# # Transformer layers with memory attention, feed-forward and final RMS norm

A Trainium2 kernel in Tile, and a series of changes to it. Each change is traced through the code, then its result is given.

The kernel keeps the 256 rows of the residual in `x_sb` and takes them through layers of attention and memory attention and, at the end, a feed-forward part and a final norm. `product` streams weight blocks by DMA, splits each into a high and a low float32r part, and accumulates three matmuls per k-step into `accp` banks. `to_klayout` turns activations with TensorE transposes and splits them the same way, while attention runs as generators that `pump` advances between the matmuls of a product. Row norms come from `Stats`, which collects sums of squares per 512-column block and takes a reciprocal square root on VectorE with an integer estimate and Newton steps. Tile orders readers after writers and reuses the slots of each tag; `tc.issue_after` adds issue-order edges.

## The inputs

The reference program's inputs, by name, type and shape:

~~~text
x: float32 [1, 256, 2048]
mem: float32 [1, 256, 2048]
norm_g: float32 [2, 2048]
w_in: float32 [2, 2048, 7168]
conv_w: float32 [2, 3, 768]
conv_b: float32 [2, 768]
diff_q_norm_g: float32 [2, 64]
diff_k_norm_g: float32 [2, 64]
lambda_q1: float32 [2, 64]
lambda_k1: float32 [2, 64]
lambda_q2: float32 [2, 64]
lambda_k2: float32 [2, 64]
diff_head_norm_g: float32 [2, 128]
mem_norm_g: float32 [2, 2048]
w_mem_kv: float32 [2, 2048, 1024]
mem_q_norm_g: float32 [2, 128]
mem_k_norm_g: float32 [2, 128]
w_out: float32 [2, 2048, 2048]
mem_2: float32 [1, 256, 2048]
positions_2: int32 [1, 256]
g_mix_2: float32 [1, 2048]
w_in_2: float32 [1, 2048, 9808]
g_cq_2: float32 [1, 512]
w_uq_2: float32 [1, 512, 1024]
w_iq_2: float32 [1, 512, 1024]
w_dsa_o_2: float32 [1, 1024, 2048]
w_moba_o_2: float32 [1, 1024, 2048]
w_out_2: float32 [1, 2048, 2048]
g_mem_q_2: float32 [1, 2048]
g_mem_kv_2: float32 [1, 2048]
w_mem_q_2: float32 [1, 2048, 512]
w_mem_kv_2: float32 [1, 2048, 1024]
w_mem_o_2: float32 [1, 512, 2048]
g_ff_2: float32 [1, 2048]
w_ff1_2: float32 [1, 2048, 8192]
w_ff2_2: float32 [1, 8192, 2048]
g_final_2: float32 [2048]
~~~

## The kernel

This version passes the check below. Parts that the changes do not touch are left out, as marked.

~~~python
import math
from contextlib import ExitStack
import concourse.bass as bass
import concourse.tile as tile
from concourse import mybir
from concourse.masks import make_identity
from concourse._compat import with_exitstack
F32 = mybir.dt.float32
F32R = mybir.dt.float32r
I32 = mybir.dt.int32
AF = mybir.ActivationFunctionType
ALU = mybir.AluOpType
AX = mybir.AxisListType
P = 128
S = 256
D = 2048
EPS = 1e-6
NEG = -1e30
TOPK = 64
ROPE_THETA = 500000.0
PSUM = bass.MemoryType.PSUM
@with_exitstack
# ... lines 23 to 29 left out
):
    nc = tc.nc
    V, A, T, G = nc.vector, nc.scalar, nc.tensor, nc.gpsimd
    cst = ctx.enter_context(tc.tile_pool(name="cst", bufs=1))
    klp = ctx.enter_context(tc.tile_pool(name="klp", bufs=1))
    wrp = ctx.enter_context(tc.tile_pool(name="wrp", bufs=4))
    wsp = ctx.enter_context(tc.tile_pool(name="wsp", bufs=3))
    scr = ctx.enter_context(tc.tile_pool(name="scr", bufs=2))
    tny = ctx.enter_context(tc.tile_pool(name="tny", bufs=4))
    accp = ctx.enter_context(tc.tile_pool(name="accp", bufs=4, space=PSUM))
    trp = ctx.enter_context(tc.tile_pool(name="trp", bufs=2, space=PSUM))
    scp = ctx.enter_context(tc.tile_pool(name="scp", bufs=2, space=PSUM))
    def rows(ap, r0, nr, c0, n):
        return ap[r0:r0 + nr, c0:c0 + n].rearrange("(k p) n -> p k n", p=P)
    x_sb = cst.tile([P, 2, D], F32, name="x_sb")
    st0 = scr.tile([32, P], F32, name="st0", tag="pT")
    nc.sync.dma_start(st0, norm_g.rearrange("l (k p) -> (l k) p", p=P))
    warm = cst.tile([P, 1], F32, name="warm")
    G.memset(warm, 0.0)
    A.activation(warm, warm, AF.Exp)
    ident = cst.tile([P, P], F32, name="ident")
    make_identity(nc, ident)
    cols = cst.tile([P, 192], F32, name="cols")
    tr = trp.tile([P, 512], F32, name="tr", tag="tr")
    T.transpose(tr[:, 0:32], st0, ident[0:32, 0:32])
    first_gains = V.tensor_copy(cols[:, 0:32], tr[:, 0:32])
    def col(i):
        return cols[:, i:i + 1]
    C_NORM, C_MEM, C_MIX, C_MEMQ, C_MEMKV, C_FF = 0, 32, 64, 80, 96, 112
    C_CW, C_CB, C_CQ, C_DH, C_MQ, C_MK, C_DQ, C_DK = 128, 164, 176, 180, 182, 184, 186, 188
    def rsqrt(dst, src, n, mul):
        v = tny.tile([P, 24], F32, name="rs_v", tag="rs_v")[:, 0:n]
        i = tny.tile([P, 24], I32, name="rs_i", tag="rs_i")[:, 0:n]
        y = tny.tile([P, 24], I32, name="rs_y", tag="rs_y")[:, 0:n]
        w = tny.tile([P, 24], F32, name="rs_w", tag="rs_w")[:, 0:n]
        V.tensor_scalar(v, src, mul, EPS, op0=ALU.mult, op1=ALU.add)
        V.tensor_scalar(i, v.bitcast(I32), 1, None, op0=ALU.logical_shift_right)
        V.tensor_scalar(y, i, -1, 0x5f3759df, op0=ALU.mult, op1=ALU.add)
        yf = y.bitcast(F32)
        for it in range(4):
            V.scalar_tensor_tensor(w, yf, -0.5, yf, op0=ALU.mult, op1=ALU.mult)
            V.tensor_tensor(w, w, v, op=ALU.mult)
            V.scalar_tensor_tensor(dst if it == 3 else yf, w, 1.5, yf, op0=ALU.add, op1=ALU.mult)
    background, delayed, newest = [], [], [None, None]
    def later(n, fn):
        delayed.append([n, fn])
    def settle():
        while delayed:
            delayed.pop(0)[1]()
    def pump():
        for d in delayed:
            d[0] -= 1
        with tc.issue_after(newest[0]):
            while delayed and delayed[0][0] <= 0:
                delayed.pop(0)[1]()
            while background:
                try:
                    next(background[0])
                    break
                except StopIteration:
                    background.pop(0)
    def drain():
        while background:
            try:
                next(background[0])
            except StopIteration:
                background.pop(0)
    def finish():
        settle()
        drain()
    class KLayout:
        def __init__(self, slot):
            self.slot, self.g = slot, {}
        def group(self, g):
            if g not in self.g:
                self.g[g] = (klp.tile([P, 4, S], F32R, name=f"{self.slot}{g}h", tag=f"{self.slot}{g}h"),
                             klp.tile([P, 4, S], F32R, name=f"{self.slot}{g}l", tag=f"{self.slot}{g}l"))
            return self.g[g]
        def __call__(self, k):
            h, l = self.group(k // 4)
            return h[:, k % 4, :], l[:, k % 4, :]
    def split(dst, src, gain=None):
        h, l = dst
        if gain is None:
            newest[1] = A.activation(h, src, AF.Copy).ins
            V.tensor_tensor(l, src, h.bitcast(F32), op=ALU.subtract)
        else:
            newest[1] = A.activation(h, src, AF.Copy, scale=gain).ins
            V.scalar_tensor_tensor(l, src, gain, h.bitcast(F32), op0=ALU.mult, op1=ALU.subtract)
    def to_klayout(kl, k0, nk, src, gain0=None):
        for j0 in range(0, nk, 2):
            nj = min(2, nk - j0)
            tr = trp.tile([P, 2, S], F32, name="tr", tag="tr")
# ... lines 123 to 126 left out
            if gain0 is None and k % 4 + nj <= 4:
                h, l = kl.group(k // 4)
                split((h[:, k % 4:k % 4 + nj, :], l[:, k % 4:k % 4 + nj, :]), tr[:, 0:nj, :])
            else:
                for j in range(nj):
                    split(kl(k + j), tr[:, j, :], None if gain0 is None else col(gain0 + j0 + j))
    def weights(src, k0, nk, c0, n, hl=None):
        raw = wrp.tile([P, 2, 512], F32, name="raw", tag="raw")
        hi, lo = hl or [wsp.tile([P, 2, 512], F32R, name=a, tag=a) for a in ("hi", "lo")]
        nc.sync.dma_start(raw[:, 0:nk, 0:n], rows(src, k0 * P, nk * P, c0, n))
        A.activation(hi[:, 0:nk, 0:n], raw[:, 0:nk, 0:n], AF.Copy)
        V.tensor_tensor(lo[:, 0:nk, 0:n], raw[:, 0:nk, 0:n], hi[:, 0:nk, 0:n].bitcast(F32),
                        op=ALU.subtract)
        return hi, lo
    def product(src, c0, n, kl, ks, kw0=0, ahead=None):
        acc = [accp.tile([P, 512], F32, name="acc", tag="acc") for _ in range(2)]
        for i in range(0, len(ks), 2):
            if ahead is not None:
                ahead(i)
            hi, lo = weights(src, ks[i] - kw0, 2, c0, n)
            for j in range(2):
                xh, xl = kl(ks[i + j])
                first, last = i + j == 0, i + j == len(ks) - 1
                for t in range(2):
                    ts = slice(t * P, (t + 1) * P)
                    o = acc[t][:, 0:n]
                    T.matmul(o, xh[:, ts], hi[:, j, 0:n], start=first, stop=False)
                    T.matmul(o, xh[:, ts], lo[:, j, 0:n], start=False, stop=False)
                    newest[0] = T.matmul(o, xl[:, ts], hi[:, j, 0:n], start=False, stop=last).ins
            pump()
        return [a[:, 0:n] for a in acc]
    ALL = list(range(16))
    def sq_tile():
        return scr.tile([P, 2, 512], F32, name="sq", tag="sq", bufs=1)
    class Stats:
        def __init__(self, name):
            self.ss = tny.tile([P, 2, 4], F32, name=f"ss_{name}", tag="ss")
            self.r = cst.tile([P, 2], F32, name=f"r_{name}")
            self.hr = cst.tile([P, 2], F32, name=f"hr_{name}")
        def add(self, t, c, src):
            A.activation(sq_tile()[:, t, :], src, AF.Square, accum_out=self.ss[:, t, c:c + 1])
        def done(self, d=D):
            tot = tny.tile([P, 2], F32, name="tot", tag="tot")
            V.tensor_reduce(tot, self.ss, op=ALU.add, axis=AX.X)
            rsqrt(self.r, tot, 2, 1.0 / d)
            V.tensor_scalar(self.hr, self.r, 0.5, None, op0=ALU.mult)
        def done_one(self, t, d=D):
            s = tny.tile([P, 24], F32, name="one", tag="rs_v")
            i = tny.tile([P, 24], I32, name="one_i", tag="rs_i")
            V.tensor_reduce(s[:, 0:1], self.ss[:, t, 0:3], op=ALU.add, axis=AX.X)
            V.tensor_scalar(s[:, 0:1], s[:, 0:1], 1.0 / d, EPS, op0=ALU.mult, op1=ALU.add)
            v = s[:, 1:2]
            V.tensor_scalar(v, self.ss[:, t, 3:4], 1.0 / d, s[:, 0:1], op0=ALU.mult, op1=ALU.add)
            V.tensor_scalar(i[:, 0:1], v.bitcast(I32), 1, None, op0=ALU.logical_shift_right)
            V.tensor_scalar(i[:, 1:2], i[:, 0:1], -1, 0x5f3759df, op0=ALU.mult, op1=ALU.add)
            V.tensor_scalar(s[:, 2:3], v, 0.25, None, op0=ALU.mult)
            V.tensor_scalar(s[:, 3:4], v, 1.0 / 16, None, op0=ALU.mult)
            V.tensor_scalar(s[:, 4:5], v, 1.0 / 64, None, op0=ALU.mult)
            y, w = i[:, 1:2].bitcast(F32), s[:, 5:6]
            for k in range(4):
                V.scalar_tensor_tensor(w, y, s[:, k + 1:k + 2], y, op0=ALU.mult, op1=ALU.mult)
                V.scalar_tensor_tensor(y, w, -3.0, y, op0=ALU.add, op1=ALU.mult)
            V.tensor_scalar(self.at(t), y, 1.0 / 16, None, op0=ALU.mult)
        def at(self, t):
            return self.r[:, t:t + 1]
        def half(self, t):
            return self.hr[:, t:t + 1]
    def memory_parts(name, src, kl, gain0, stats):
        for c in range(4):
            part = scr.tile([P, 2, 512], F32, name=f"mem_{name}", tag="tok")
            nc.sync.dma_start(part, rows(src[0], 0, S, c * 512, 512))
            yield
            for t in range(2):
                stats.add(t, c, part[:, t, :])
            to_klayout(kl, 4 * c, 4, lambda t, j: part[:, t, j * P:(j + 1) * P], gain0 + 4 * c)
            yield
        stats.done()
    def residual(w, ks, kl, gain0, slot, stats, half=False, nxt=True):
        new = KLayout(slot) if nxt else None
        for c in range(4):
            ps = product(w, c * 512, 512, kl, ks)
            xs = [x_sb[:, t, c * 512:(c + 1) * 512] for t in range(2)]
            for t in range(2):
                if half:
                    V.scalar_tensor_tensor(xs[t], ps[t], 0.5, xs[t], op0=ALU.mult, op1=ALU.add)
                else:
                    V.tensor_tensor(xs[t], ps[t], xs[t], op=ALU.add)
                stats.add(t, c, xs[t])
            if nxt:
                later(2, lambda c=c, xs=xs: to_klayout(
                    new, 4 * c, 4, lambda t, j: xs[t][:, j * P:(j + 1) * P], gain0 + 4 * c))
        stats.done()
        return new
    def normed_heads(ps, n, hd, r, name):
        nh = n // hd
        q = scr.tile([P, 2, 512], F32, name=name, tag="tok")
        sq = sq_tile()
        for t in range(2):
            A.activation(q[:, t, 0:n], ps[t], AF.Copy, scale=r.at(t))
        A.activation(sq[:, :, 0:n], q[:, :, 0:n], AF.Square)
        ss = tny.tile([P, 16], F32, name="hss", tag="hss")[:, 0:2 * nh]
        rs = tny.tile([P, 16], F32, name="hrs", tag="hrs")[:, 0:2 * nh]
        V.tensor_reduce(ss, sq.rearrange("p t (h d) -> p (t h) d", d=hd), op=ALU.add, axis=AX.X)
        rsqrt(rs, ss, 2 * nh, 1.0 / hd)
        q3 = q.rearrange("p t (h d) -> p (t h) d", d=hd)
        V.tensor_tensor(q3, q3, rs.unsqueeze(2).to_broadcast([P, 2 * nh, hd]), op=ALU.mult)
        return q
    def heads_to(dst, h0, q, nh, gain=None):
        for j0 in range(0, nh, 2):
            nj = min(2, nh - j0)
            tr = trp.tile([P, 2, S], F32, name="tr", tag="tr")
            for j in range(nj):
                for t in range(2):
                    T.transpose(tr[:, j, t * P:(t + 1) * P], q[:, t, (j0 + j) * P:(j0 + j + 1) * P], ident)
            o = dst[:, h0 + j0:h0 + j0 + nj, :]
            if gain is None:
                A.activation(o, tr[:, 0:nj, :], AF.Copy)
            else:
                A.activation(o, tr[:, 0:nj, :], AF.Copy, scale=gain)
    def silu_gate(dst, ps, r, n):
        th = sq_tile()
        for t in range(2):
            A.activation(th[:, t, 0:n], ps[t], AF.Tanh, scale=r.half(t))
            V.scalar_tensor_tensor(dst[t], th[:, t, 0:n], 1.0, ps[t], op0=ALU.add, op1=ALU.mult)
    def probs_T(p, pT):
        tr = trp.tile([P, 4, P], F32, name="tr", tag="tr")
        for t in range(2):
            for k in range(2):
                T.transpose(tr[:, 2 * t + k, :], p[:, t, k * P:(k + 1) * P], ident)
        A.activation(pT, tr, AF.Copy)
    def memory_probs(qT, kT, h, pT, sums):
        sc = P ** -0.5
        ps = scp.tile([P, 2, S], F32, name="sc", tag="sc")
        for t in range(2):
            T.matmul(ps[:, t, :], qT[:, h, t * P:(t + 1) * P], kT[:, h, :], start=True, stop=True)
        mx = tny.tile([P, 2], F32, name="mx", tag="mx")
        V.tensor_reduce(mx, ps, op=ALU.max, axis=AX.X)
        V.tensor_scalar(mx, mx, -sc, None, op0=ALU.mult)
        z = scr.tile([P, 2, S], F32, name="z", tag="z")
        for t in range(2):
            A.activation(z[:, t, :], ps[:, t, :], AF.Exp, scale=sc, bias=mx[:, t:t + 1],
                         accum_out=sums[:, t:t + 1])
        V.reciprocal(sums, sums)
        yield
        yield
        probs_T(z, pT)
        yield
    def memory_attention(qT, kT, v, after):
        sums = tny.tile([P, 4, 2], F32, name="sums", tag="msums", bufs=1)
        for h in range(4):
            pT = scr.tile([P, 4, P], F32, name="pT", tag="pT")
            yield from memory_probs(qT, kT, h, pT, sums[:, h, :])
            po = trp.tile([P, 2, P], F32, name="po", tag="tr")
            for t in range(2):
                for k in range(2):
                    T.matmul(po[:, t, :], pT[:, 2 * t + k, :], v[:, k, h * P:(h + 1) * P],
                             start=k == 0, stop=k == 1)
            after(h, po, sums[:, h, :])
            yield
    kl = KLayout("A")
    r_x = Stats("x0")
    def first_input(i):
        if i % 4:
            return
        cs = slice(i * P, i * P + 512)
        nc.sync.dma_start(x_sb[:, :, cs], rows(x[0], 0, S, i * P, 512))
        to_klayout(kl, i, 4, lambda t, j: x_sb[:, t, (i + j) * P:(i + j + 1) * P], C_NORM + i)
        with tc.issue_after(newest[1]):
            for t in range(2):
                r_x.add(t, i // 4, x_sb[:, t, cs])
    with tc.issue_after(first_gains.ins):
        first_acc = product(w_in[0], 3072, 512, kl, ALL, ahead=first_input)
    r_x.done()
    st1 = scr.tile([96, P], F32, name="st1", tag="z")
    st2 = scr.tile([64, P], F32, name="st2", tag="z")
    for c in range(2):
        nc.sync.dma_start(st2[58:60, c * 64:(c + 1) * 64], diff_q_norm_g)
        nc.sync.dma_start(st2[60:62, c * 64:(c + 1) * 64], diff_k_norm_g)
    nc.sync.dma_start(st2[62:64, :], mem_q_norm_g)
    nc.sync.dma_start(st2[0:36, :], conv_w.rearrange("l w (k p) -> (l w k) p", p=P))
    nc.sync.dma_start(st2[36:48, :], conv_b.rearrange("l (k p) -> (l k) p", p=P))
    nc.sync.dma_start(st2[48:52, :], g_cq_2.rearrange("l (k p) -> (l k) p", p=P))
    nc.sync.dma_start(st2[52:54, :], diff_head_norm_g)
    nc.sync.dma_start(st2[54:56, :], mem_q_norm_g)
    nc.sync.dma_start(st2[56:58, :], mem_k_norm_g)
    nc.sync.dma_start(st1[0:32, :], mem_norm_g.rearrange("l (k p) -> (l k) p", p=P))
    for i, g in enumerate((g_mix_2, g_mem_q_2, g_mem_kv_2, g_ff_2)):
        nc.sync.dma_start(st1[32 + 16 * i:48 + 16 * i, :], g.rearrange("l (k p) -> (l k) p", p=P))
    lamv = scr.tile([P, 4, 2, 64], F32, name="lamv", tag="pT")
    for i, v in enumerate((lambda_q1, lambda_k1, lambda_q2, lambda_k2)):
        nc.sync.dma_start(lamv[:, i], bass.AP(tensor=v.tensor, offset=v.offset,
                                        ap=[[0, P], [64, 2], [1, 64]]))
    pos_i = cst.tile([P, 2], I32, name="pos_i")
    with nc.allow_non_contiguous_dma(reason="256 positions"):
        nc.sync.dma_start(pos_i, positions_2.rearrange("o (t p) -> p (o t)", p=P))
    tr = trp.tile([P, 512], F32, name="tr", tag="tr")
    T.transpose(tr[:, 0:96], st1, ident[0:96, 0:96])
    T.transpose(tr[:, 96:160], st2, ident[0:64, 0:64])
    V.tensor_copy(cols[:, 32:192], tr[:, 0:160])
    prods = cst.tile([P, 8], F32, name="prods")
# ... lines 327 to 331 left out
    inv = cst.tile([P, 16], F32, name="inv")
    for j in range(16):
        G.memset(inv[:, j:j + 1], float(ROPE_THETA ** (-j * (2.0 / 32))))
    halfpi = cst.tile([P, 1], F32, name="halfpi")
    G.memset(halfpi, math.pi / 2)
    pos_f = cst.tile([P, 2], F32, name="pos_f")
    V.tensor_copy(pos_f, pos_i)
    cos32 = cst.tile([P, 2, 32], F32, name="cos32")
    sin32 = cst.tile([P, 2, 32], F32, name="sin32")
    ang = tny.tile([P, 2, 16], F32, name="ang", tag="ang")
    turn = tny.tile([P, 2, 16], F32, name="turn", tag="ang")
    for t in range(2):
        V.tensor_scalar(ang[:, t], inv, pos_f[:, t:t + 1], None, op0=ALU.mult)
    MAGIC = 12582912.0
# ... lines 346 to 360 left out
    cos16 = cst.tile([P, 2, 16], F32, name="cos16")
    sin16 = cst.tile([P, 2, 16], F32, name="sin16")
    V.tensor_copy(cos16, cos32[:, :, 0:32:2])
    V.tensor_copy(sin16, sin32[:, :, 0:32:2])
    lprod = tny.tile([P, 2, 2, 64], F32, name="lprod", tag="lprod", bufs=1)
    V.tensor_tensor(lprod[:, 0], lamv[:, 0], lamv[:, 1], op=ALU.mult)
    V.tensor_tensor(lprod[:, 1], lamv[:, 2], lamv[:, 3], op=ALU.mult)
    lsum = tny.tile([P, 4], F32, name="lsum", tag="lsum")
    V.tensor_reduce(lsum, lprod.rearrange("p a l d -> p (a l) d"), op=ALU.add, axis=AX.X)
    lexp = tny.tile([P, 4], F32, name="lexp", tag="lsum")
    A.activation(lexp, lsum, AF.Exp)
    nlam = cst.tile([P, 2], F32, name="nlam")
# ... lines 373 to 375 left out
    dist = cst.tile([P, 2, S], F32, name="dist")
    dist_n = scr.tile([P, 512], F32, name="dist_n", tag="z")
# ... lines 378 to 380 left out
    causal = cst.tile([P, 384], F32, name="causal")
# ... lines 382 to 386 left out
    def first_layer(l, kl, r_x, p1):
        w = w_in[l]
        qkT = p1.tile([P, 12, S], F32, name="qkT", tag="qkT")
# ... lines 390 to 394 left out
            def turn_qk(i=i, q=q):
                for j in range(0, 4, 2):
                    h = 4 * i + j
                    heads_to(qkT, h, q[:, :, j * P:(j + 2) * P], 2, prods[:, l:l + 1] if h < 6 else None)
# ... lines 399 to 402 left out
        mkT = p1.tile([P, 4, S], F32, name="mkT", tag="mkT")
        mqT = p1.tile([P, 4, S], F32, name="mqT", tag="mqT")
        mv = p1.tile([P, 2, 512], F32, name="mv", tag="mv")
# ... lines 406 to 415 left out
        mg = p1.tile([P, 2, 512], F32, name="mg", tag="mg")
        ps = product(w, 6656, 512, kl, ALL)
        silu_gate([mg[:, t, :] for t in range(2)], ps, r_x, 512)
        def after(h, po, rinv):
            f = tny.tile([P, 2], F32, name="mf", tag="mf")
            V.tensor_tensor(f, rinv, r_x.hr, op=ALU.mult)
            hs = slice(h * P, (h + 1) * P)
            for t in range(2):
                V.scalar_tensor_tensor(mg[:, t, hs], po[:, t, :], f[:, t:t + 1], mg[:, t, hs],
                                       op0=ALU.mult, op1=ALU.mult)
            to_klayout(y, 12 + h, 1, lambda t, j: mg[:, t, hs])
        settle()
        background.append(memory_attention(mqT, mkT, mv, after))
        v = p1.tile([P, 2, 768], F32, name="v", tag="v")
        dg = p1.tile([P, 2, 768], F32, name="dg", tag="dg")
# ... lines 431 to 437 left out
        def diff_attention():
            sums = tny.tile([P, 6, 2, 2], F32, name="sums", tag="sums", bufs=1)
            oss = tny.tile([P, 6, 2], F32, name="oss", tag="oss", bufs=1)
            dflat = dist.rearrange("p t k -> p (t k)")
            for h in range(6):
                z = scr.tile([P, 2, 2, S], F32, name="zd", tag="zd", bufs=1)
                sc = [scp.tile([P, 2, S], F32, name="sc", tag="sc") for _ in range(2)]
# ... lines 445 to 453 left out
                mx = tny.tile([P, 4], F32, name="mx4", tag="mx4")
# ... lines 455 to 461 left out
                cf = tny.tile([P, 2], F32, name="cf", tag="cf")
# ... lines 463 to 469 left out
                pT = scr.tile([P, 4, P], F32, name="pT", tag="pT")
                probs_T(z[:, 0], pT)
                yield
                po = trp.tile([P, 2, P], F32, name="po", tag="tr")
# ... lines 474 to 479 left out
                junk = scr.tile([P, 2, P], F32, name="junk", tag="z")
# ... lines 481 to 483 left out
            f = tny.tile([P, 6, 2], F32, name="f", tag="f")
            r0 = tny.tile([P, 6, 2], F32, name="r0", tag="f")
# ... lines 486 to 500 left out
            for h in range(6):
                hs = slice(h * P, (h + 1) * P)
                tr = trp.tile([P, S], F32, name="tr", tag="tr")
# ... lines 504 to 511 left out
        ax = p1.tile([P, 2, 768], F32, name="ax", tag="ax")
        ab0 = p1.tile([P, 2, 512], F32, name="ab0", tag="mkT")
        ab1 = p1.tile([P, 2, 256], F32, name="ab1", tag="mqT")
        def ab(t, d0, n):
            return ab0[:, t, d0:d0 + n] if d0 < 512 else ab1[:, t, d0 - 512:d0 - 512 + n]
        rb = tny.tile([P, 2], F32, name="rb", tag="rb")
# ... lines 518 to 522 left out
        def conv(c):
            tr = trp.tile([P, 2, S], F32, name="tr", tag="tr")
# ... lines 525 to 528 left out
            u = scr.tile([P, S + 2], F32, name="u", tag="u")
            z = scr.tile([P, S], F32, name="zc", tag="zc")
# ... lines 531 to 568 left out
    with tc.tile_pool(name="p1", bufs=1) as p1:
# ... lines 570 to 572 left out
    p2 = p2ctx.enter_context(tc.tile_pool(name="p2", bufs=1))
    w = w_in_2[0]
    def rope(q, h0, nh, hd, cos, sin):
        rd = 32 if hd == P else 16
        half = rd // 2
        tmp = scr.tile([P, 2, 8, 16], F32, name="rt", tag="z")
# ... lines 579 to 589 left out
    def roped_heads(ps, s0, nh, r, dst, h0):
        q = scr.tile([P, 2, 512], F32, name="rq", tag="tok")
        for t in range(2):
            A.activation(q[:, t, 0:nh * P], ps[t][:, s0:s0 + nh * P], AF.Copy, scale=r.at(t))
        rope(q, 0, nh, P, cos32, sin32)
        later(2, lambda: heads_to(dst, h0, q, nh))
    yk = KLayout("B")
    ps = product(w, 0, 512, kl, ALL)
    cq = scr.tile([P, 2, 512], F32, name="cq", tag="tok")
# ... lines 599 to 607 left out
    qbT = p2.tile([P, 8, S], F32, name="qbT", tag="qbT")
    idx = scr.tile([P, 1024], F32, name="idx", tag="zd", bufs=1)
    kiT, selb, score = idx[:, 0:256], idx[:, 256:640], idx[:, 640:1024]
    wi = p2.tile([P, 2, 16], F32, name="wi", tag="wi")
    ps = product(w, 2560, 336, kl, ALL)
    ki = scr.tile([P, 2, P], F32, name="ki", tag="zc", bufs=2)
# ... lines 614 to 618 left out
    tr = trp.tile([P, 2, P], F32, name="tr", tag="tr")
# ... lines 620 to 626 left out
    kaT = p2.tile([P, 8, S], F32, name="kaT", tag="kaT")
    qaT = p2.tile([P, 8, S], F32, name="qaT", tag="qaT")
    qiT = p2.tile([P, 8, S], F32, name="qiT", tag="vb")
# ... lines 630 to 632 left out
    for i in range(2):
        ps = product(w_iq_2[0], 512 * i, 512, cql, list(range(4)))
        q = scr.tile([P, 2, 512], F32, name="rq", tag="tok")
# ... lines 636 to 639 left out
    KW = ((0, 128), (128, 256))
    def index_scores():
        V.tensor_copy(score, causal)
        for j in range(8):
            for c in range(2):
                hp = slice(64 * c, 64 * c + 64)
                ps = scp.tile([P, 512], F32, name="sc", tag="sc")
                for t, (lo, n) in enumerate(KW):
                    T.matmul(ps[:, lo:lo + n], qiT[hp, j, t * P:(t + 1) * P], kiT[hp, 0:n],
                             start=True, stop=True)
                rl = scr.tile([P, 512], F32, name="rl", tag="z")[:, 0:384]
                A.activation(rl, ps[:, 0:384], AF.Relu)
                for t, (lo, n) in enumerate(KW):
                    V.scalar_tensor_tensor(score[:, lo:lo + n], rl[:, lo:lo + n],
                                           wi[:, t, 2 * j + c:2 * j + c + 1], score[:, lo:lo + n],
                                           op0=ALU.mult, op1=ALU.add)
                yield
        m8 = tny.tile([P, 2, 8], F32, name="m8", tag="m8", bufs=1)
        for _ in range(TOPK // 8):
            for t, (lo, n) in enumerate(KW):
                V.max(out=m8[:, t, :], in_=score[:, lo:lo + n])
                V.match_replace(out=score[:, lo:lo + n], in_to_replace=m8[:, t, :],
                                in_values=score[:, lo:lo + n], imm_value=-3e38)
            yield
        V.tensor_scalar(selb, score, -2e38, NEG, op0=ALU.is_ge, op1=ALU.mult)
# ... lines 665 to 668 left out
    def causal_attention(qT, kT, v, bias, y, k0):
        sc = P ** -0.5
        for h in range(8):
            ps = scp.tile([P, 512], F32, name="sc", tag="sc")
            for t, (lo, n) in enumerate(KW):
                T.matmul(ps[:, lo:lo + n], qT[:, h, t * P:(t + 1) * P], kT[:, h, 0:n], start=True, stop=True)
            z = scr.tile([P, 512], F32, name="z", tag="z")
            V.scalar_tensor_tensor(z[:, 0:384], ps[:, 0:384], sc, bias, op0=ALU.mult, op1=ALU.add)
            yield
            mx = tny.tile([P, 2], F32, name="mx", tag="mx")
            sm = tny.tile([P, 2], F32, name="sm", tag="sm")
            for t, (lo, n) in enumerate(KW):
                V.tensor_reduce(mx[:, t:t + 1], z[:, lo:lo + n], op=ALU.max, axis=AX.X, negate=True)
            for t, (lo, n) in enumerate(KW):
                A.activation(z[:, lo:lo + n], z[:, lo:lo + n], AF.Exp, bias=mx[:, t:t + 1],
                             accum_out=sm[:, t:t + 1])
            V.reciprocal(sm, sm)
            for t, (lo, n) in enumerate(KW):
                V.tensor_scalar(z[:, lo:lo + n], z[:, lo:lo + n], sm[:, t:t + 1], None, op0=ALU.mult)
            yield
            yield
            tr = trp.tile([P, 512], F32, name="tr", tag="tr")
            for j, a in enumerate((0, 128, 256)):
                T.transpose(tr[:, j * P:(j + 1) * P], z[:, a:a + P], ident)
            pT = scr.tile([P, 512], F32, name="pT", tag="pT")
            A.activation(pT[:, 0:384], tr[:, 0:384], AF.Copy)
            yield
            po = trp.tile([P, S], F32, name="po", tag="tr")
            hs = slice(h * P, (h + 1) * P)
            T.matmul(po, v[:, 0, hs], pT[:, 0:256], start=True, stop=False)
            T.matmul(po[:, P:S], v[:, 1, hs], pT[:, 256:384], start=False, stop=True)
            split(y(k0 + h), po)
            yield
# ... lines 702 to 704 left out
    va = p2.tile([P, 2, 1024], F32, name="va", tag="va")
    for i in range(2):
        ps = product(w, 1536 + 512 * i, 512, kl, ALL)
        for t in range(2):
            A.activation(va[:, t, 512 * i:512 * i + 512], ps[t], AF.Copy, scale=r_x.at(t))
    settle()
    background.append(causal_attention(qaT, kaT, va, selb, yk, 0))
    kbT = p2.tile([P, 8, S], F32, name="kbT", tag="kbT")
# ... lines 713 to 715 left out
    vb = p2.tile([P, 2, 1024], F32, name="vb", tag="vb")
    for i in range(2):
        ps = product(w, 4688 + 512 * i, 512, kl, ALL)
        for t in range(2):
            A.activation(vb[:, t, 512 * i:512 * i + 512], ps[t], AF.Copy, scale=r_x.at(t))
    settle()
    background.append(causal_attention(qbT, kbT, vb, causal, yk, 8))
    mg2 = [p2.tile([P, 2, 1024], F32, name=f"mg{i}", tag=("qaT", "kaT")[i]) for i in range(2)]
    def merged(t, c):
        return mg2[c // 2][:, t, (c % 2) * 512:(c % 2) * 512 + 512]
    for c in range(4):
        pg = product(w, 5712 + 512 * c, 512, kl, ALL)
        while len(background) > 1:
            pump()
        py = product(w_dsa_o_2[0], 512 * c, 512, yk, list(range(8)))
        th = sq_tile()
        for t in range(2):
            A.activation(th[:, t, :], pg[t], AF.Tanh, scale=r_x.half(t))
            V.scalar_tensor_tensor(merged(t, c), th[:, t, :], 1.0, py[t], op0=ALU.add, op1=ALU.mult)
    finish()
    ml = KLayout("A")
    def turn_merged(c):
        to_klayout(ml, 4 * c, 4, lambda t, j: merged(t, c)[:, j * P:(j + 1) * P])
    for c in range(4):
# ... lines 740 to 743 left out
        py = product(w_moba_o_2[0], 512 * c, 512, yk, list(range(8, 16)), 8)
        th = sq_tile()
        for t in range(2):
            A.activation(th[:, t, :], pg[t], AF.Tanh, scale=r_x.half(t))
            V.scalar_tensor_tensor(th[:, t, :], th[:, t, :], 1.0, py[t], op0=ALU.add, op1=ALU.mult)
            V.tensor_tensor(merged(t, c), merged(t, c), th[:, t, :], op=ALU.add)
    later(2, lambda: turn_merged(3))
    r_m2 = Stats("hm")
    hm = residual(w_out_2[0], ALL, ml, C_MEMQ, "B", r_m2, half=True)
    r_k2 = Stats("m2")
    mem_l = KLayout("A")
    mqT = p2.tile([P, 4, S], F32, name="mqT2", tag="qbT")
    mkT = p2.tile([P, 4, S], F32, name="mkT2", tag="kbT")
    mv = p2.tile([P, 2, 512], F32, name="mv2", tag="va")
    mp = p2.tile([P, 4, 4, P], F32, name="mp", tag="qaT")
    def plain_heads(ps, r, dst):
        q = scr.tile([P, 2, 512], F32, name="pq", tag="tok")
        for t in range(2):
            A.activation(q[:, t, :], ps[t], AF.Copy, scale=r.at(t))
        later(1, lambda: heads_to(dst, 0, q, 4))
    background.append(memory_parts("b2", mem_2, mem_l, C_MEMKV, r_k2))
    ps = product(w_mem_q_2[0], 0, 512, hm, ALL)
# ... lines 766 to 769 left out
    sums = tny.tile([P, 4, 2], F32, name="sums2", tag="sums", bufs=1)
    def two_heads(h):
        for _ in zip(*[memory_probs(mqT, mkT, i, mp[:, i], sums[:, i, :]) for i in (h, h + 1)]):
            yield
# ... lines 774 to 776 left out
    for t in range(2):
        A.activation(mv[:, t, :], ps[t], AF.Copy, scale=r_k2.at(t))
    finish()
    ym = KLayout("B")
    for h in range(4):
        po = trp.tile([P, 2, P], F32, name="po", tag="tr")
# ... lines 783 to 786 left out
        o = scr.tile([P, 2, P], F32, name="mo", tag="zc")
        for t in range(2):
            V.tensor_scalar(o[:, t, :], po[:, t, :], sums[:, h, t:t + 1], None, op0=ALU.mult)
        to_klayout(ym, h, 1, lambda t, j: o[:, t, :])
    r_f = Stats("hf")
    hf = residual(w_mem_o_2[0], list(range(4)), ym, C_FF, "A", r_f)
    p2ctx.close()
    p3 = ctx.enter_context(tc.tile_pool(name="p3", bufs=1))
    gf = p3.tile([P, D], F32, name="gf", tag="gf")
    A.dma_start(gf, bass.AP(tensor=g_final_2.tensor, offset=g_final_2.offset, ap=[[0, P], [1, D]]))
    r_o = Stats("out")
    last_w = []
    def last_weights():
        kw = KLayout("A")
        for u in range(8):
            if u < 4:
                hl = [a.rearrange("p a n -> p (a n)").rearrange("p (k n) -> p k n", k=2) for a in kw.group(u)]
            else:
                hl = [p3.tile([P, 2, 512], F32R, name=f"w{u}{a}", tag=f"w{u}{a}") for a in "hl"]
            last_w.append(weights(w_ff2_2[0], 48 + 2 * u, 2, 1536, 512, hl))
            yield
    for qu in range(4):
        hid = KLayout("B")
        for c in range(4):
            ps = product(w_ff1_2[0], (4 * qu + c) * 512, 512, hf, ALL)
            r = scr.tile([P, 2, 512], F32, name="r", tag="tok")
            for t in range(2):
                A.activation(r[:, t, :], ps[t], AF.Relu, scale=r_f.at(t))
            A.activation(r, r, AF.Square)
            later(2, lambda c=c, r=r: to_klayout(hid, 4 * c, 4, lambda t, j: r[:, t, j * P:(j + 1) * P]))
        if qu == 3:
            background.append(last_weights())
        for c in range(4 if qu < 3 else 3):
            ps = product(w_ff2_2[0][qu * 2048:(qu + 1) * 2048], 512 * c, 512, hid, ALL)
            for t in range(2):
                xs = x_sb[:, t, c * 512:(c + 1) * 512]
                V.tensor_tensor(xs, ps[t], xs, op=ALU.add)
                if qu == 3:
                    r_o.add(t, c, xs)
                    V.tensor_tensor(xs, xs, gf[:, c * 512:(c + 1) * 512], op=ALU.mult)
    finish()
    for t in range(2):
        acc = accp.tile([P, 512], F32, name="acc", tag="acc")
        ts = slice(t * P, (t + 1) * P)
        for k in range(16):
            (hi, lo), (xh, xl) = last_w[k // 2], hid(k)
            j = k % 2
            T.matmul(acc, xh[:, ts], hi[:, j, :], start=k == 0, stop=False)
            T.matmul(acc, xh[:, ts], lo[:, j, :], start=False, stop=False)
            T.matmul(acc, xl[:, ts], hi[:, j, :], start=False, stop=k == 15)
        xs = x_sb[:, t, 1536:2048]
        V.tensor_tensor(xs, acc, xs, op=ALU.add)
        r_o.add(t, 3, xs)
        r_o.done_one(t)
        for c in range(3):
            cs = slice(c * 512, (c + 1) * 512)
            if c == 1:
                V.tensor_scalar(x_sb[:, t, cs], x_sb[:, t, cs], r_o.at(t), None, op0=ALU.mult)
            else:
                A.activation(x_sb[:, t, cs], x_sb[:, t, cs], AF.Copy, scale=r_o.at(t))
        V.scalar_tensor_tensor(xs, xs, r_o.at(t), gf[:, 1536:2048], op0=ALU.mult, op1=ALU.mult)
        for c in (1, 0):
            cs = slice(c * 1024, (c + 1) * 1024)
            (nc.sync if c else A).dma_start(out[0, t * P:(t + 1) * P, cs], x_sb[:, t, cs])
_INS = [
    "x", "mem", "norm_g", "w_in", "conv_w", "conv_b", "diff_q_norm_g", "diff_k_norm_g",
    "lambda_q1", "lambda_k1", "lambda_q2", "lambda_k2", "diff_head_norm_g", "mem_norm_g",
    "w_mem_kv", "mem_q_norm_g", "mem_k_norm_g", "w_out", "mem_2", "positions_2", "g_mix_2",
    "w_in_2", "g_cq_2", "w_uq_2", "w_iq_2", "w_dsa_o_2", "w_moba_o_2", "w_out_2", "g_mem_q_2",
    "g_mem_kv_2", "w_mem_q_2", "w_mem_kv_2", "w_mem_o_2", "g_ff_2", "w_ff1_2", "w_ff2_2",
    "g_final_2",
]
def kernel(**inputs):
# ... lines 860 to 863 left out
    from concourse.bass_utils import run_bass_kernel_spmd as _run
    nc = _bacc.Bacc("TRN2", target_bir_lowering=False, num_devices=1)
    arrays, args = {}, []
    for name in _INS:
        a = _np.ascontiguousarray(inputs[name])
        arrays[f"in_{name}_dram"] = a
        args.append(nc.dram_tensor(f"in_{name}_dram", a.shape, _mybir.dt.from_np(a.dtype),
                                   kind="ExternalInput").ap())
    o = nc.dram_tensor("out_0_dram", (1, S, D), _mybir.dt.float32, kind="ExternalOutput").ap()
# ... lines 873 to 877 left out
~~~

## The check

Each version is built for the chip and then run in the instruction-level simulator with its race detector on. The run must end, and the outputs must be finite and agree with the reference within bounds. A version can fail by a data race (a PSUM bank conflict among them), a semaphore race, a deadlock, NaN or inf, wrong values, a read of memory that it has not written, or a refusal by the build. The simulator fills memory that was never written with NaN and refuses most reads of bytes that still belong to an earlier tile. Tile gives a tile its slot at its first write; tiles of one tag take their slots in the order in which the code first writes them, while other ready work may be reordered; a deadlock over slots is found when the kernel is built.

## Change 1, to the kernel above

~~~diff
--- before.py
+++ after.py
@@ -159,8 +159,8 @@
     def sq_tile():
         return scr.tile([P, 2, 512], F32, name="sq", tag="sq", bufs=1)
     class Stats:
-        def __init__(self, name):
-            self.ss = tny.tile([P, 2, 4], F32, name=f"ss_{name}", tag="ss")
+        def __init__(self, name, n=4):
+            self.ss = tny.tile([P, 2, n], F32, name=f"ss_{name}", tag=f"ss{n}", bufs=4 if n == 4 else 1)
             self.r = cst.tile([P, 2], F32, name=f"r_{name}")
             self.hr = cst.tile([P, 2], F32, name=f"hr_{name}")
         def add(self, t, c, src):
@@ -170,23 +170,20 @@
             V.tensor_reduce(tot, self.ss, op=ALU.add, axis=AX.X)
             rsqrt(self.r, tot, 2, 1.0 / d)
             V.tensor_scalar(self.hr, self.r, 0.5, None, op0=ALU.mult)
-        def done_one(self, t, d=D):
+        def done_last(self, t, parts, d=D):
             s = tny.tile([P, 24], F32, name="one", tag="rs_v")
-            i = tny.tile([P, 24], I32, name="one_i", tag="rs_i")
-            V.tensor_reduce(s[:, 0:1], self.ss[:, t, 0:3], op=ALU.add, axis=AX.X)
+            V.tensor_reduce(s[:, 0:1], self.ss[:, t, 0:parts[0]], op=ALU.add, axis=AX.X)
             V.tensor_scalar(s[:, 0:1], s[:, 0:1], 1.0 / d, EPS, op0=ALU.mult, op1=ALU.add)
-            v = s[:, 1:2]
-            V.tensor_scalar(v, self.ss[:, t, 3:4], 1.0 / d, s[:, 0:1], op0=ALU.mult, op1=ALU.add)
-            V.tensor_scalar(i[:, 0:1], v.bitcast(I32), 1, None, op0=ALU.logical_shift_right)
-            V.tensor_scalar(i[:, 1:2], i[:, 0:1], -1, 0x5f3759df, op0=ALU.mult, op1=ALU.add)
-            V.tensor_scalar(s[:, 2:3], v, 0.25, None, op0=ALU.mult)
-            V.tensor_scalar(s[:, 3:4], v, 1.0 / 16, None, op0=ALU.mult)
-            V.tensor_scalar(s[:, 4:5], v, 1.0 / 64, None, op0=ALU.mult)
-            y, w = i[:, 1:2].bitcast(F32), s[:, 5:6]
-            for k in range(4):
-                V.scalar_tensor_tensor(w, y, s[:, k + 1:k + 2], y, op0=ALU.mult, op1=ALU.mult)
-                V.scalar_tensor_tensor(y, w, -3.0, y, op0=ALU.add, op1=ALU.mult)
-            V.tensor_scalar(self.at(t), y, 1.0 / 16, None, op0=ALU.mult)
+            n = 0
+            for c in parts[:-1]:
+                V.tensor_tensor(s[:, n + 1:n + 2], self.ss[:, t, c:c + 1], s[:, n:n + 1], op=ALU.add)
+                n += 1
+            last, y, v, w = self.ss[:, t, parts[-1]:parts[-1] + 1], s[:, 4:5], s[:, 5:6], s[:, 6:7]
+            A.activation(y, last, AF.Sqrt, bias=s[:, n:n + 1])
+            V.reciprocal(y, y)
+            V.tensor_scalar(v, last, s[:, n:n + 1], None, op0=ALU.add)
+            V.scalar_tensor_tensor(w, y, v, y, op0=ALU.mult, op1=ALU.mult)
+            V.scalar_tensor_tensor(self.at(t), w, -3.0, y, op0=ALU.add, op1=ALU.mult)
         def at(self, t):
             return self.r[:, t:t + 1]
         def half(self, t):
@@ -794,7 +791,8 @@
     p3 = ctx.enter_context(tc.tile_pool(name="p3", bufs=1))
     gf = p3.tile([P, D], F32, name="gf", tag="gf")
     A.dma_start(gf, bass.AP(tensor=g_final_2.tensor, offset=g_final_2.offset, ap=[[0, P], [1, D]]))
-    r_o = Stats("out")
+    V.tensor_scalar(gf, gf, -0.5, None, op0=ALU.mult)
+    r_o = Stats("out", 6)
     last_w = []
     def last_weights():
         kw = KLayout("A")
@@ -826,28 +824,31 @@
                     V.tensor_tensor(xs, xs, gf[:, c * 512:(c + 1) * 512], op=ALU.mult)
     finish()
     for t in range(2):
-        acc = accp.tile([P, 512], F32, name="acc", tag="acc")
         ts = slice(t * P, (t + 1) * P)
-        for k in range(16):
-            (hi, lo), (xh, xl) = last_w[k // 2], hid(k)
-            j = k % 2
-            T.matmul(acc, xh[:, ts], hi[:, j, :], start=k == 0, stop=False)
-            T.matmul(acc, xh[:, ts], lo[:, j, :], start=False, stop=False)
-            T.matmul(acc, xl[:, ts], hi[:, j, :], start=False, stop=k == 15)
-        xs = x_sb[:, t, 1536:2048]
-        V.tensor_tensor(xs, acc, xs, op=ALU.add)
-        r_o.add(t, 3, xs)
-        r_o.done_one(t)
-        for c in range(3):
-            cs = slice(c * 512, (c + 1) * 512)
-            if c == 1:
-                V.tensor_scalar(x_sb[:, t, cs], x_sb[:, t, cs], r_o.at(t), None, op0=ALU.mult)
+        halves = ((0, 256), (256, 256)) if t else ((0, 512),)
+        for h, (n0, nn) in enumerate(halves):
+            acc = accp.tile([P, 512], F32, name="acc", tag="acc")[:, 0:nn]
+            for k in range(16):
+                (hi, lo), (xh, xl) = last_w[k // 2], hid(k)
+                j = k % 2
+                wh, wl = hi[:, j, n0:n0 + nn], lo[:, j, n0:n0 + nn]
+                T.matmul(acc, xh[:, ts], wh, start=k == 0, stop=False)
+                T.matmul(acc, xh[:, ts], wl, start=False, stop=False)
+                T.matmul(acc, xl[:, ts], wh, start=False, stop=k == 15)
+            xs = x_sb[:, t, 1536 + n0:1536 + n0 + nn]
+            V.tensor_tensor(xs, acc, xs, op=ALU.add)
+            A.activation(sq_tile()[:, t, n0:n0 + nn], xs, AF.Square, scale=D ** -0.5,
+                         accum_out=r_o.ss[:, t, 3 + h:4 + h])
+        r_o.done_last(t, [3 + h for h in range(len(halves))])
+        for c in (1, 0, 3, 2):
+            xs = x_sb[:, t, c * 512:(c + 1) * 512]
+            if c == 3:
+                V.scalar_tensor_tensor(xs, xs, r_o.at(t), gf[:, 1536:2048], op0=ALU.mult, op1=ALU.mult)
+            elif c == 1:
+                V.tensor_scalar(xs, xs, r_o.at(t), None, op0=ALU.mult)
             else:
-                A.activation(x_sb[:, t, cs], x_sb[:, t, cs], AF.Copy, scale=r_o.at(t))
-        V.scalar_tensor_tensor(xs, xs, r_o.at(t), gf[:, 1536:2048], op0=ALU.mult, op1=ALU.mult)
-        for c in (1, 0):
-            cs = slice(c * 1024, (c + 1) * 1024)
-            (nc.sync if c else A).dma_start(out[0, t * P:(t + 1) * P, cs], x_sb[:, t, cs])
+                A.activation(xs, xs, AF.Copy, scale=r_o.at(t))
+            (A if c == 2 else nc.sync).dma_start(out[0, t * P:(t + 1) * P, c * 512:(c + 1) * 512], xs)
 _INS = [
     "x", "mem", "norm_g", "w_in", "conv_w", "conv_b", "diff_q_norm_g", "diff_k_norm_g",
     "lambda_q1", "lambda_k1", "lambda_q2", "lambda_k2", "diff_head_norm_g", "mem_norm_g",
~~~

The change gives `Stats` a column count, replaces `done_one` with `done_last` built on `AF.Sqrt`, scales `gf` by -0.5, and splits the last product and the output stores. Two things are to be checked: whether the factor `done_last` leaves in `r_o.at(t)` cancels the one in `gf` for every column block, and whether the columns of `r_o.ss` it sums are all written and equally scaled.

`done_last` sets `w` to v·y² and then writes `r_o.at(t)` as (w - 3)·y. `y` is the reciprocal of `AF.Sqrt` of `last` plus its bias, so w is close to 1 and the stored factor is -2 over the root of v, with one Newton correction included. `gf` is multiplied by -0.5 directly after its load, ahead of every reader. Blocks 0 to 2 take `gf` once under `if qu == 3:` and `r_o.at(t)` once at the end; block 3 takes both in one `V.scalar_tensor_tensor`. In all four blocks -2 times -0.5 gives 1.

`r_o.add(t, c, xs)` fills columns 0 to 2 with plain sums of squares, and `done_last` reduces `0:parts[0]`, which is 0:3, and multiplies by `1.0 / d`. Later columns come from a Square with `scale=D ** -0.5`, so they are already divided by 2048. `parts` is [3] for t = 0 and [3, 4] for t = 1, matching the one or two halves that write them. Column 5, and column 4 of t = 0, are unwritten and unread. Each half has its own `acc` and runs all sixteen k-steps from its own `start`, and the four stores of a row block cover its 2048 columns, each after its scaling.

Verdict: it passes the check.

Result: the version passed the check.

## Change 2, on top of change 1

~~~diff
--- before.py
+++ after.py
@@ -66,10 +66,10 @@
         V.tensor_scalar(i, v.bitcast(I32), 1, None, op0=ALU.logical_shift_right)
         V.tensor_scalar(y, i, -1, 0x5f3759df, op0=ALU.mult, op1=ALU.add)
         yf = y.bitcast(F32)
-        for it in range(4):
+        for it in range(3):
             V.scalar_tensor_tensor(w, yf, -0.5, yf, op0=ALU.mult, op1=ALU.mult)
             V.tensor_tensor(w, w, v, op=ALU.mult)
-            V.scalar_tensor_tensor(dst if it == 3 else yf, w, 1.5, yf, op0=ALU.add, op1=ALU.mult)
+            V.scalar_tensor_tensor(dst if it == 2 else yf, w, 1.5, yf, op0=ALU.add, op1=ALU.mult)
     background, delayed, newest = [], [], [None, None]
     def later(n, fn):
         delayed.append([n, fn])
~~~

The change runs three Newton steps in `rsqrt` where there were four, and moves the write of `dst` to the step `it == 2`. Two things are to be checked: whether the last step that runs is the one that writes `dst`, and whether three steps from the 0x5f3759df estimate bring every caller's result within the bounds.

`for it in range(3):` gives `it` the values 0, 1 and 2. Steps 0 and 1 write `yf` back in place, and at 2 the expression `dst if it == 2 else yf` selects `dst`, computed from the `w` and `yf` of that same step. `dst` is therefore written once per call, by the last instruction of the loop, and `Stats.done` and `normed_heads` read it after that write.

The estimate from 0x5f3759df is within 3.5 percent for any positive v, and `v` is a mean of squares plus `EPS`. The fp32 arithmetic on the integers rounds to steps of about 128 in a pattern with a 23-bit mantissa, near 1e-5 of the value, which does not alter that figure. A Newton step turns a relative error e into about 1.5·e²: 3.5e-2 becomes 1.8e-3, then 5e-6, then 4e-11. The third step already ends below the fp32 spacing of 1.2e-7. The error is relative, so the size of v in a caller does not matter. `done_last` computes its own root and does not call `rsqrt`.

Verdict: it passes the check.

Result: the version passed the check.

## Change 3, to the kernel above

~~~diff
--- before.py
+++ after.py
@@ -66,10 +66,10 @@
         V.tensor_scalar(i, v.bitcast(I32), 1, None, op0=ALU.logical_shift_right)
         V.tensor_scalar(y, i, -1, 0x5f3759df, op0=ALU.mult, op1=ALU.add)
         yf = y.bitcast(F32)
-        for it in range(4):
+        for it in range(3):
             V.scalar_tensor_tensor(w, yf, -0.5, yf, op0=ALU.mult, op1=ALU.mult)
             V.tensor_tensor(w, w, v, op=ALU.mult)
-            V.scalar_tensor_tensor(dst if it == 3 else yf, w, 1.5, yf, op0=ALU.add, op1=ALU.mult)
+            V.scalar_tensor_tensor(dst if it == 2 else yf, w, 1.5, yf, op0=ALU.add, op1=ALU.mult)
     background, delayed, newest = [], [], [None, None]
     def later(n, fn):
         delayed.append([n, fn])
@@ -159,8 +159,8 @@
     def sq_tile():
         return scr.tile([P, 2, 512], F32, name="sq", tag="sq", bufs=1)
     class Stats:
-        def __init__(self, name):
-            self.ss = tny.tile([P, 2, 4], F32, name=f"ss_{name}", tag="ss")
+        def __init__(self, name, n=4):
+            self.ss = tny.tile([P, 2, n], F32, name=f"ss_{name}", tag=f"ss{n}", bufs=4 if n == 4 else 1)
             self.r = cst.tile([P, 2], F32, name=f"r_{name}")
             self.hr = cst.tile([P, 2], F32, name=f"hr_{name}")
         def add(self, t, c, src):
@@ -794,7 +794,8 @@
     p3 = ctx.enter_context(tc.tile_pool(name="p3", bufs=1))
     gf = p3.tile([P, D], F32, name="gf", tag="gf")
     A.dma_start(gf, bass.AP(tensor=g_final_2.tensor, offset=g_final_2.offset, ap=[[0, P], [1, D]]))
-    r_o = Stats("out")
+    V.tensor_scalar(gf, gf, -0.5, None, op0=ALU.mult)
+    r_o = Stats("out", 6)
     last_w = []
     def last_weights():
         kw = KLayout("A")
~~~

The change cuts the Newton steps in `rsqrt` to three, gives `Stats` a column count with six for `r_o`, and multiplies `gf` by -0.5 after its load. Two things are to be checked: whether three steps bring each `rsqrt` result within the bounds, and whether the value `done_one` writes to `r_o.at(t)` carries the factor that cancels the -0.5 in `gf`.

`rsqrt` starts from the 0x5f3759df estimate, within 3.5 percent, and each step turns a relative error e into about 1.5·e²: 1.8e-3, 5e-6, 4e-11. Three steps reach fp32 rounding, and `dst if it == 2` writes the result in the last one. This place holds. The six columns of `r_o.ss` also do no harm, since `done_one` reads only `0:3` and `3:4`, all written.

`done_one` runs four steps of the form y = (w - 3)·y. Each multiplies the root by -2, and the scales v, v/4, v/16 and v/64 follow that growth. Four factors of -2 make +16, and the closing `V.tensor_scalar(self.at(t), y, 1.0 / 16, None, op0=ALU.mult)` removes it. `r_o.at(t)` is therefore the plain positive reciprocal root, with no factor of -2.

Blocks 0 to 2 are multiplied by `gf` in the `qu == 3` loop and block 3 in the final `V.scalar_tensor_tensor`. With `gf` at -0.5 times the gain, every element stored to `out` is -0.5 times its proper value.

Verdict: it gives wrong values.

Result: the version gave wrong values.

~~~text
output 0 (1, 256, 2048): relative error 1.500e+00 (under 2e-2 is asked for); farthest at (0, 21, 71): 20.479171752929688 for -40.95827102661133
~~~
